# Start phase rebalanced: low parts of weight slots 2 and 3 made by accumulating DMA, two modulation sums begun on the scalar engine, narrow direct columns for the second modulation group, and the opening matmuls reordered

A Trainium2 kernel in raw Bass, reviewed for correctness before it was run.

## The reference

~~~python
import jax, jax.numpy as jnp
from jax import lax
import numpy as np
D_MODEL = 1024
BATCH = 1
SEQ = 512
DEPTH = 2
EXPAND = 2
E_WIDTH = EXPAND * D_MODEL
CONV_W = 3
CHUNK = 128
SG_HEADS = 8
SG_HEAD_DIM = E_WIDTH // SG_HEADS
N_MIXERS = 2
N_A = (DEPTH + 1) // 2
N_B = DEPTH // 2
EPS = 1e-6
kernel_name = "hybrid_shortconv_gmlp_adaln_encoder"
def _rmsnorm(x, g):
    xf = x.astype(jnp.float32)
    y = xf * lax.rsqrt(jnp.mean(xf * xf, axis=-1, keepdims=True) + EPS)
    return (y * g.astype(jnp.float32)).astype(x.dtype)
def _layernorm(x, g, b):
    xf = x.astype(jnp.float32)
    mu = jnp.mean(xf, axis=-1, keepdims=True)
    var = jnp.mean(jnp.square(xf - mu), axis=-1, keepdims=True)
    y = (xf - mu) * lax.rsqrt(var + EPS)
    return (y * g.astype(jnp.float32) + b.astype(jnp.float32)).astype(x.dtype)
def _modulation(c, w_mod, b_mod):
    m = jax.nn.silu(c) @ w_mod + b_mod
    shift, scale, gate = jnp.split(m, 3, axis=-1)
    return shift[:, None, :], scale[:, None, :], gate[:, None, :]
def _short_conv_mixer(h, w_in, w_conv, w_out):
    proj = h @ w_in
    z, bg, cg, xh = jnp.split(proj, 4, axis=-1)
    y = cg * xh
    yp = jnp.pad(y, ((0, 0), (1, 1), (0, 0)))
    y = (yp[:, :-2] * w_conv[:, 0] + yp[:, 1:-1] * w_conv[:, 1]
         + yp[:, 2:] * w_conv[:, 2])
    y = bg * y * jax.nn.silu(z)
    return y @ w_out
def _spatial_gating_mixer(h, w_in, ln_g, ln_b, w_s, b_s, w_out):
    bsz, s, _ = h.shape
    proj = h @ w_in
    z = proj[..., :E_WIDTH]
    uv = jax.nn.gelu(proj[..., E_WIDTH:], approximate=False)
    u, v = jnp.split(uv, 2, axis=-1)
    v = _layernorm(v, ln_g, ln_b)
    vc = v.reshape(bsz, s // CHUNK, CHUNK, SG_HEADS, SG_HEAD_DIM)
    sv = jnp.einsum('gpq,bnqge->bnpge', w_s, vc) + b_s.T[None, None, :, :, None]
    sv = sv.reshape(bsz, s, E_WIDTH)
    y = u * sv * jax.nn.silu(z)
    return y @ w_out
def setup_inputs(seed: int = 0) -> dict:
    key = jax.random.key(seed)
    ks = jax.random.split(key, 16)
    f32 = jnp.float32
    D, E = D_MODEL, E_WIDTH
    x = jax.random.normal(ks[0], (BATCH, SEQ, D), f32)
    c = jax.random.normal(ks[1], (BATCH, D), f32)
    norm_g = 1.0 + 0.05 * jax.random.normal(ks[2], (DEPTH, D), f32)
    w_mod = 0.2 * D ** -0.5 * jax.random.normal(ks[3], (DEPTH, D, 3 * D), f32)
    b_mod = 0.02 * jax.random.normal(ks[4], (DEPTH, 3 * D), f32)
    a_w_in = D ** -0.5 * jax.random.normal(ks[5], (N_A, D, 4 * E), f32)
    a_w_conv = CONV_W ** -0.5 * jax.random.normal(ks[6], (N_A, E, CONV_W), f32)
    a_w_out = E ** -0.5 * jax.random.normal(ks[7], (N_A, E, D), f32)
    b_w_in = D ** -0.5 * jax.random.normal(ks[8], (N_B, D, 3 * E), f32)
    b_ln_g = 1.0 + 0.05 * jax.random.normal(ks[9], (N_B, E), f32)
    b_ln_b = 0.02 * jax.random.normal(ks[10], (N_B, E), f32)
    b_w_s = CHUNK ** -0.5 * jax.random.normal(ks[11], (N_B, SG_HEADS, CHUNK, CHUNK), f32)
    b_b_s = 1.0 + 0.1 * jax.random.normal(ks[12], (N_B, SG_HEADS, CHUNK), f32)
    b_w_out = E ** -0.5 * jax.random.normal(ks[13], (N_B, E, D), f32)
    final_g = 1.0 + 0.05 * jax.random.normal(ks[14], (D,), f32)
    return {"x": x, "c": c, "norm_g": norm_g, "w_mod": w_mod, "b_mod": b_mod,
            "a_w_in": a_w_in, "a_w_conv": a_w_conv, "a_w_out": a_w_out,
            "b_w_in": b_w_in, "b_ln_g": b_ln_g, "b_ln_b": b_ln_b,
            "b_w_s": b_w_s, "b_b_s": b_b_s, "b_w_out": b_w_out,
            "final_g": final_g}
def reference(x, c, norm_g, w_mod, b_mod, a_w_in, a_w_conv, a_w_out,
              b_w_in, b_ln_g, b_ln_b, b_w_s, b_b_s, b_w_out, final_g):
    for i in range(DEPTH):
        shift, scale, gate = _modulation(c, w_mod[i], b_mod[i])
        h = _rmsnorm(x, norm_g[i]) * (1.0 + scale) + shift
        j = i // N_MIXERS
        if i % N_MIXERS == 0:
            y = _short_conv_mixer(h, a_w_in[j], a_w_conv[j], a_w_out[j])
        else:
            y = _spatial_gating_mixer(h, b_w_in[j], b_ln_g[j], b_ln_b[j],
                                      b_w_s[j], b_b_s[j], b_w_out[j])
        x = x + gate * y
    return _rmsnorm(x, final_g)
_drawn_inputs = setup_inputs
def setup_inputs(seed=0):
    import zlib
    import numpy as np
    out = dict(_drawn_inputs(seed))
    spreads = {}
    factors = {'norm_g': 5.288, 'b_mod': 3.064, 'b_ln_g': 45.952, 'b_ln_b': 189.746, 'b_b_s': 23.921}
    for name, (base, spread) in spreads.items():
        noise = np.random.default_rng([zlib.crc32(name.encode()), seed]).standard_normal(out[name].shape)
        drawn = base * np.exp(spread * noise) if base else spread * noise
        out[name] = __import__('jax').numpy.asarray(drawn.astype(out[name].dtype))
    for name, factor in factors.items():
        out[name] = (out[name] * factor).astype(out[name].dtype)
    return out
~~~

## The kernel before

This version passed the check below.

Parts that the change does not touch are left out, as marked.

~~~python
from contextlib import ExitStack
import numpy as np
import concourse.bass as bass
from concourse import mybir
F32 = mybir.dt.float32
F32R = mybir.dt.float32r
ACT = mybir.ActivationFunctionType
ALU = mybir.AluOpType
P = 128
D = 1024
S = 512
E = 2048
KD = D // P
KE = E // P
NCH = S // P
HALF = S // 2
EPS = 1e-6
SLOT = 1024
RING = 4
N_RSQRT = 6
X_STEPS = KD + 2 + 1
SQUARES = KD + 2
SQ_STEPS = 1 + 6 + 2
SQ_START = 7
FREE = 2
WARM = (28, 3, 2)
WARM_END = 5
LEAD = 0
AHEAD = 3
OFF = 6
PAIRS = KE // 2
DPAIRS = KD // 2
W_AOUT = 8
W_BV = W_AOUT + 4 * DPAIRS
W_BUZ = W_BV + 16
W_BOUT = W_BUZ
W_END = W_BOUT + 4 * DPAIRS
UZ_SLOTS = 4 * PAIRS
Q_MINUS_W = -4
BY_DMA = (5, 4, 6, 7)
START_ORDER = (["s0"] * 4 + [0] + ["s1"] * 4 + [2, 1] + ["s2"] * 4 + [3, 5] + ["s3"] * 4
               + [4, 6, 7, "m0", "m1", "m2", "m3"])
S_AT = [[q for q, what in enumerate(START_ORDER) if what == f"s{kp}"] for kp in range(4)]
CUT_ORDER = [what for what in START_ORDER if not isinstance(what, str)]
Q_START = len(START_ORDER)
Q_RING = Q_START - 4
W_ROUNDS = len(CUT_ORDER) // RING
S_RING = 12
S_DIRECT = (2, 1, 0, 0)
WIDE = 120
WIDE_AT = 32
A_ORDER = ["m0", "m1", "m2", "m3", 0, 1, 2, 3, 4, 5, 6, 7]
Q_LATE = Q_START + len(A_ORDER) * (PAIRS - 1)
ORDER = ("Q1 Q5 Q6 Q2 Q7 Q4", "Q1 Q3 Q6 Q5 Q2 Q7 Q4", "Q1 Q3 Q6 Q5 Q2 Q7 Q4", "Q1 Q3 Q6 Q5 Q7 Q2 Q4 Q3")
PER_STEP = 28
NTH = {}
# ... lines 57 to 61 left out
ORDER_B = ("Q1 Q5 Q6 Q2 Q7 Q4", "Q1 Q3 Q6 Q5 Q7 Q2 Q4 Q3")
PER_STEP_B = 14
NTH_B = {}
# ... lines 65 to 67 left out
N_W = 3584
LOOP_MODS = {1: 10, 2: 12, 3: 14, 4: 16, 5: 18, 6: 8, 7: 9}
AOUT_MODS = [[(13, 0), (13, 1)], [(15, 0), (15, 1), (17, 0), (17, 1)], [(19, 0), (19, 1), (11, 0), (11, 1)], []]
BOUT_MODS = [[(20, 0), (20, 1)], [(21, 0), (21, 1), (22, 0), (22, 1)], [(23, 0), (23, 1)]]
ACC_AT = {10: 0, 12: 1, 14: 2, 16: 3, 18: 4, 8: 5, 9: 6, 13: 7, 15: 8, 17: 9, 19: 0, 11: 1, 20: 0, 21: 1, 22: 2, 23: 3}
COLUMNS = [[[(8, 0), (8, 1), (9, 0), (9, 1), (10, 0), (10, 1)],
# ... lines 74 to 76 left out
FOLDS = {(0, 0, 3): ([12, 14, 16, 18], 0, 0), (0, 1, 2): ([13, 15, 17], 4, 6), (0, 2, 2): ([19, 11], 0, 10),
         (1, 1, 2): ([21, 22], 0, 16)}
FOLD_AT = {g: at + n for groups, at, _ in FOLDS.values() for n, g in enumerate(groups)}
PH = P // 2
N_LOOP_MODS = 2 * len(LOOP_MODS)
# ... lines 82 to 87 left out
C_NORM = 0
C_BMOD = C_NORM + 2 * KD
C_C = C_BMOD + 6 * KD
C_LNG = C_C + KD
C_LNB = C_LNG + KE
C_FG = C_LNB + KE
C_CONV = C_FG + KD
N_COL = C_CONV + 3 * KE
def build(nc, stream, xt, cols_d, wst_d, bs_d, out):
    ctx = ExitStack()
    with ctx:
        def sb(name, shape, dt=F32):
            return ctx.enter_context(nc.sbuf_tensor(name, shape, dt))
        def sem(name):
            return ctx.enter_context(nc.semaphore(name))
# ... lines 103 to 172 left out
        pp = [ctx.enter_context(nc.psum_tensor(f"pp{b}", [P, S], F32)) for b in range(4)]
        p_aux = ctx.enter_context(nc.psum_tensor("p_aux", [P, 4, S], F32))
        p_small, p_rstd = p_aux[:, 0, :], p_aux[:, 1, :]
        p_pair = [p_aux[:, 2 + u, :] for u in range(2)]
        x_kept = nc.dram_tensor("x_kept", (P, KD, S), F32, kind="Internal").ap()
        x_of = [x, x_b]
        bank_a_b, bank_b_b, bank_c_b = [p_pair[0], p_pair[1]], [pp[2], pp[0]], [pp[3], pp[1]]
        bank_a = [pp[0], p_pair[1]]
        bank_b = [pp[1], pp[2]]
        bank_c = [p_pair[0], pp[3]]
        landed = [sem(f"landed{j}") for j in range(RING)]
        consumed = sem("consumed")
        hi_cut = sem("hi_cut")
        blocks = sem("blocks")
        cols_in, x_in, ws_in, bs_in = sem("cols_in"), [sem(f"x_in{k}") for k in range(4)], sem("ws_in"), sem("bs_in")
        consts = sem("consts")
        sc_ready = sem("sc_ready")
        acc_used = sem("acc_used")
        rs_summed = sem("rs_summed")
        sq_ready = sem("sq_ready")
        ms_in, s_used, wide_ready = [sem(f"ms_in{j}") for j in range(S_RING)], sem("s_used"), sem("wide_ready")
        conv_first = sem("conv_first")
        neg_w, w_lo_in = sem("neg_w"), [sem(f"w_lo_in{j}") for j in range(RING)]
        direct_done = sem("direct_done")
        sq_added = sem("sq_added")
        stat_sum, var_ready, power_ready = sem("stat_sum"), sem("var_ready"), sem("power_ready")
        half_done = sem("half_done")
        diag_ready, rstd_bc = sem("diag_ready"), sem("rstd_bc")
        amp_ready = sem("amp_ready")
        h_scaled = sem("h_scaled")
        h_made, h_hi_cut, h_cut = sem("h_made"), sem("h_hi_cut"), sem("h_cut")
        cg_ready, xh_used, sz_ready, bg_used = sem("cg_ready"), sem("xh_used"), sem("sz_ready"), sem("bg_used")
        y_cut = sem("y_cut")
        x_updated = sem("x_updated")
        v_gelu = sem("v_gelu")
        u_done = sem("u_done")
        vn_cut, sv_done, sv_used = sem("vn_cut"), sem("sv_done"), sem("sv_used")
        z_done_b, y_made_b, x_out, x_back = sem("z_done_b"), sem("y_made_b"), sem("x_out"), [sem(f"x_back{k}") for k in range(4)]
# ... lines 211 to 219 left out
        b11_hi, b11_cut, b2_in = sem("b11_hi"), sem("b11_cut"), [sem(f"b2_in{par}") for par in range(2)]
        t_sum, t_hi_cut, t_cut = sem("t_sum"), sem("t_hi_cut"), sem("t_cut")
        prod, copied, c_sum = sem("prod"), sem("copied"), sem("c_sum")
        conv_in, conv_mid, z_done, y_made, y_hi_cut = (sem(n) for n in ("conv_in", "conv_mid", "z_done", "y_made",
                                                                       "y_hi_cut"))
        m_in, m_used, mod_read = sem("m_in"), sem("m_used"), sem("mod_read")
        fold_moved, folded = sem("fold_moved"), sem("folded")
        ml_in = [sem(f"ml_in{b}") for b in range(4)]
        x_again = [sem(f"x_again{k}") for k in range(4)]
        def w_at(w):
            n = CUT_ORDER.index(w)
            return n % RING, 16 * (n // RING + 1)
        def low_made(w):
            n = CUT_ORDER.index(w)
            earlier = sum(v in BY_DMA for v in CUT_ORDER[n % RING:n:RING])
            return (w_lo_in[n % RING], 16 * (earlier + 1)) if w in BY_DMA else (consumed, n + 1)
        def s_at(kp, j):
            n = 4 * kp + j
            return n % S_RING, 16 * (n // S_RING + 1)
        def small(kp):
            if kp < 2:
                return [p_small[:, WIDE_AT + WIDE * t:WIDE_AT + WIDE * t + 1] for t in range(4)]
            return [p_small[:, 4 * kp + t:4 * kp + t + 1] for t in range(4)]
        def small_pair(kp, first):
            if kp < 2:
                return p_small[:, WIDE_AT:WIDE_AT + 4 * WIDE].rearrange("p (t e) -> p t e", e=WIDE)[:, first:first + 2, 0]
            return p_small[:, 4 * kp + first:4 * kp + first + 2]
        ALL = slice(0, S)
        halves = [slice(0, HALF), slice(HALF, S)]
        def x_squared(k):
            return x_sq[:, k, :]
        def pair_nth(i, g):
            return 4 * i + (g - 4)
        def made(i, g, name):
            return PER_STEP * i + (PER_STEP * (g // 4 - 1) + NTH[g % 4, name])
        def of_pair(i, g, each, more):
            return 4 * each * i + (each * (g - 4) + more)
        def of_slot(i, g, before):
            return 32 * i + 16 * (g // 2 - 1 + before)
        def made_b(i, g, name):
# ... lines 260 to 275 left out
        def _(sp):
            for k in range(4):
                sp.dma_start(x_s[:, 2 * k:2 * k + 2, :], xt[:, 2 * k:2 * k + 2, :]).then_inc(x_in[k], 16)
            for q, what in enumerate(START_ORDER[:Q_RING]):
                if isinstance(what, str):
# ... lines 281 to 284 left out
                    if kp == 3:
                        if j < S_DIRECT[0]:
                            sp.wait_ge(direct_done, j + 1)
                        else:
                            sp.wait_ge(s_used, j + 1 - S_DIRECT[0])
                    sp.dma_start(raw_s[:, slot, :], stream[q, :, :]).then_inc(ms_in[slot], 16)
                else:
                    n = CUT_ORDER.index(what)
                    if n >= RING:
                        sp.wait_ge(*low_made(CUT_ORDER[n - RING]))
                    sp.dma_start(raw[:, n % RING, :], stream[q, :, :]).then_inc(landed[n % RING], 16)
            def load_slot(i, g, half):
                q = Q_START + 4 + 12 * (i + g // 4 - 1) + 2 * (g % 4) + half
# ... lines 298 to 307 left out
            for g in range(2):
                for half in range(2):
                    sp.wait_ge(*low_made(CUT_ORDER[len(CUT_ORDER) - RING + 2 * g + half]))
                    load_slot(1, g, half)
            load_mod(1, 0)
            for i in range(1, PAIRS):
                for g in range(2, 6 if i < PAIRS - 1 else 4):
# ... lines 315 to 319 left out
                    if g == 5:
                        load_mod(i + 1, 0)
            def load_late(w, known=False):
                if not known:
                    sp.wait_ge(consumed, w + (Q_MINUS_W - 3))
                q = w + (Q_LATE - W_AOUT) + (UZ_SLOTS if w >= W_BOUT else 0)
                sp.dma_start(raw[:, w % 4, :], stream[q, :, :]).then_inc(landed[w % 4], 16)
# ... lines 327 to 366 left out
            def load_pair_b(i, g):
                for half in range(2):
                    j = 2 * g + half
                    if i == 0:
                        sp.wait_ge(consumed, W_BUZ + j + (Q_MINUS_W - 3))
                    sp.dma_start(raw[:, j, :], stream[W_BUZ + 4 * i + j + (Q_LATE - W_AOUT), :, :]).then_inc(landed[j], 16)
            def pair_used_b(i, g):
# ... lines 374 to 418 left out
        def _(pool):
# ... lines 420 to 437 left out
            for k in range(N_RSQRT):
# ... lines 439 to 443 left out
                if k == 0:
                    for n, w in enumerate(BY_DMA):
                        slot = w_at(w)[0]
                        pool.wait_ge(neg_w, n + 1)
                        pool.dma_start(w_lo_s[:, w % 4, :].bitcast(F32), raw[:, slot, :],
                                       accum_op=ALU.add).then_inc(w_lo_in[slot], 16)
                    with pool.Fori(1, PAIRS) as i:
                        for g in range(4):
# ... lines 452 to 467 left out
        def _(act):
# ... lines 469 to 471 left out
            act.sem_inc(copied_b, OFF)
            def cut_hi(w, slot, land, first=False, to=w_hi):
                act.wait_ge(landed[slot[1]], land)
                if not first:
                    act.wait_ge(blocks, 2 * w - (2 * AHEAD - FREE))
                act.activation(to[:, slot[0], :], raw[:, slot[1], :], ACT.Copy).then_inc(hi_cut, 1)
            def cut_hi_start(w):
                slot, land = w_at(w)
                cut_hi(w, (w % 4, slot), land, first=w <= AHEAD, to=w_hi_s)
                if w in BY_DMA:
                    act.activation(w_lo_s[:, w % 4, :], raw[:, slot, :], ACT.Copy, scale=-1.0).then_inc(neg_w, 1)
            def cut_hi_late(n, s, layer=0):
                w = s + AHEAD
                if layer or not isinstance(n, int) or 4 * n + w < W_BUZ:
                    cut_hi(4 * n + w, (w % 4, w % 4), 16 * (n + 15 + w // 4 + layer * UZ_SLOTS // 4), to=(w_hi, w_hi_b)[layer])
            def h_tiles(layer, done, tiles, at):
                for k in tiles:
                    act.wait_ge(h_scaled, done + k + 1)
                    if not layer:
                        for to, by in ((h_hi[:, k, at], h_hi_cut), (hf[:, k, at], h_made)):
                            act.activation(to, hf[:, k, at], ACT.Identity, scale=amp[:, k:k + 1],
                                           bias=mod[:, k:k + 1]).then_inc(by, 1)
                        continue
                    act.activation(staged(layer, k, at), staged(layer, k, at), ACT.Identity,
                                   scale=amp[:, KD * layer + k:KD * layer + k + 1],
                                   bias=mod[:, 3 * KD * layer + k:3 * KD * layer + k + 1]).then_inc(h_made, 1)
                    act.wait_ge(h_made, done + k + 1)
                    act.activation(h_hi[:, k, at], staged(layer, k, at), ACT.Copy).then_inc(h_hi_cut, 1)
            act.dma_start(cols[:, :], cols_d[:, :]).then_inc(cols_in, 16)
            act.wait_ge(cols_in, 16)
            act.activation(silu_c[:, :], cols[:, C_C:C_C + KD], ACT.Silu).then_inc(sc_ready, 1)
            for k in range(KD):
                act.wait_ge(x_in[k // 2], 16)
                act.activation(x_squared(k), x_s[:, k, :], ACT.Square).then_inc(sq_ready, 1)
            for kp, before, after in ((0, [0], [2]), (1, [1], []), (2, [3, 5], [4, 6]), (3, [7], [])):
                if kp == 0:
                    act.wait_ge(consts, 3)
                    act.wait_ge(power_ready, 1)
                    act.wait_ge(sq_added, SQ_START)
                    for st in range(2):
                        ins = act.activation(work[:, 0, P * st:P * (st + 1)], ident[:, :], ACT.Copy,
                                             scale=rstd[:, st:st + 1])
                    ins.then_inc(diag_ready, 1)
                    cut_hi_start(0)
                if kp:
                    for w in before:
                        cut_hi_start(w)
                act.wait_ge(amp_ready, kp + 1)
                h_tiles(0, 0, (2 * kp, 2 * kp + 1), ALL)
                for w in after:
                    cut_hi_start(w)
            def whole(i, g):
                par = g % 2
                r = raw[:, 2 * par, :].rearrange("p (k u e) -> p k u e", u=2, e=P)
                return r[:, :, 0, :], wh[par][:, B_11:N_W].rearrange("p (k e) -> p k e", e=P)
            def cut_b11(i, g, first=False):
                b11, hi = whole(i, g)
                act.wait_ge(landed[2 * (g % 2)], of_slot(i, g, W_ROUNDS))
                if first:
                    act.wait_ge(blocks, FREE + (10, 16)[g])
                else:
                    act.wait_ge(prod, made(i, g - 2, "Q1"))
                act.activation(hi, b11, ACT.Copy).then_inc(b11_hi, 1)
            def hi_b2(i, g, first=False):
                par = g % 2
                act.wait_ge(landed[2 * par + 1], of_slot(i, g, W_ROUNDS))
# ... lines 538 to 540 left out
            def neg_b2(i, g):
                par = g % 2
                act.activation(wl[par][:, B_2:B_11], raw[:, 2 * par + 1, :], ACT.Copy, scale=-1.0).then_inc(neg, 1)
            def hi_t(i, g, n, first=False):
                act.wait_ge(t_sum, of_pair(i, g, 3, (1, 3)[n]))
                if not first:
                    act.wait_ge(prod, made(i, g - 2, "Q4"))
                at = slice(1024 * n, 1024 * (n + 1))
                act.activation(wh[g % 2][:, at], wt[g % 2][:, at], ACT.Copy).then_inc(t_hi_cut, 1)
            def copy_p(i, g, n, early=False):
                act.wait_ge(prod, made(i, g, ("Q1", "Q6", "Q7")[n]))
                if not early:
                    act.wait_ge(c_sum, of_pair(i, g, 3, OFF - 3))
                act.activation(pc[:, g % 2, (0, 2, 1)[n], :], bank_a[g % 2][:, 0:HALF], ACT.Copy).then_inc(copied, 1)
            def hi_s(n):
                act.wait_ge(s_sum, (1, 2, 4, 3)[n])
                act.activation(s_hi[:, n, :, :], s_f[:, n, :, :], ACT.Copy).then_inc(s_hi_cut, 1)
            def conv_centre(i, u):
                act.wait_ge(conv_in, i)
                if u == 0:
                    act.wait_ge(y_made, i)
                act.activation(work[:, u, :], tmp[:, 2 + u, :], ACT.Copy,
                               scale=cols[:, bass.ds(2 * i + (C_CONV + KE + u), 1)]).then_inc(conv_mid, 1)
            def silu_z(i, u):
                act.wait_ge(c_sum, of_pair(i, 2, 3, OFF + 2 + u))
                act.activation(zs[:, u, :], zs[:, u, :], ACT.Silu, scale=(1.0, -1.0)[u]).then_inc(z_done, 1)
            hi_s(0)
            hi_s(1)
            for u in range(2):
                act.wait_ge(blocks, FREE + 9)
                act.activation(tmp[:, 2 + u, :], pp[u][:, :], ACT.Copy).then_inc(cg_ready, 1)
            cut_b11(1, 0, first=True)
            hi_b2(1, 0, first=True)
# ... lines 574 to 576 left out
            for u in range(2):
                act.wait_ge(xh_used, u + 1)
                act.activation(work[:, u, :], tmp[:, 2 + u, :], ACT.Copy,
                               scale=cols[:, C_CONV + KE + u:C_CONV + KE + u + 1]).then_inc(conv_first, 1)
            hi_s(2)
            for u in range(2):
                act.wait_ge(blocks, FREE + 10 + u + 1)
                act.activation(tmp[:, u, :], p_pair[u][:, :], ACT.Silu).then_inc(sz_ready, 1)
            hi_s(3)
            def beside_first():
# ... lines 587 to 626 left out
            def cut_hi_first(w):
                act.wait_ge(landed[w % 4], 16 * (w // 4 + 15))
                act.wait_ge(prod, made(PAIRS - 1, 2, "Q3"))
                act.activation(w_hi[:, w % 4, :], raw[:, w % 4, :], ACT.Copy).then_inc(hi_cut, 1)
            def y_high(n, name):
                act.wait_ge(prod, made(PAIRS - 1, 3, name))
                act.wait_ge(y_made, n + 1)
                act.activation(y_hi[:, 2 * n:2 * n + 2, :], y32[:, 2 * n:2 * n + 2, :], ACT.Copy).then_inc(y_hi_cut, 1)
            beside_first()
            with act.Fori(1, PAIRS - 1) as i:
# ... lines 637 to 804 left out
            def cut_hi_first_b(w):
                act.wait_ge(landed[w % 4], 16 * (w // 4 + 15 + UZ_SLOTS // 4))
                act.wait_ge(prod_b, made_b(PAIRS - 1, 1, "Q5"))
                act.activation(w_hi_b[:, w % 4, :], raw[:, w % 4, :], ACT.Copy).then_inc(hi_cut, 1)
            def y_high_b(n, name):
                act.wait_ge(prod_b, made_b(PAIRS - 1, 1, name))
                act.wait_ge(y_made_b, n + 1)
                act.activation(y_hi[:, 2 * n:2 * n + 2, :], y32[:, 2 * n:2 * n + 2, :], ACT.Copy).then_inc(y_hi_cut, 1)
            copy_p_b(last, 1, 0)
            copy_p_b(last, 1, 1)
# ... lines 815 to 840 left out
        def _(pe):
            for s in free_at_start["pe"]:
                pe.sem_inc(s, FREE)
            def unit(out, stationary, rhs_hi, rhs_lo, kts, first, last, beside=None):
                for n, kt in enumerate(kts):
                    hi, lo = stationary(n)
# ... lines 847 to 852 left out
            def weights(ring, u, of=None):
                return lambda n: tuple(a[:, ring, 256 * n + P * u:256 * n + P * (u + 1)]
                                       for a in (of or (w_hi, w_lo)))
            def rows(a, at=ALL):
                return lambda kt: a[:, kt, at]
            def keep_clock(n):
                for _ in range(n):
                    pe.matmul(pp[3][:, 0:P], ones[:, :], ones[:, :], start=True, stop=True)
            def column(layer, j, n):
                group, t = COLUMNS[layer][j][n]
                if n == 0:
# ... lines 864 to 880 left out
                if n == len(COLUMNS[layer][j]) - 1:
                    mm.then_inc(acc_used, 1)
            def half_sums(layer, half):
                pe.wait_ge(sq_added, SQ_START + SQ_STEPS * layer + 1 + 6 + half + 1)
# ... lines 885 to 892 left out
            def broadcast(out, n, at):
                pe.wait_ge(diag_ready, n)
                pe.matmul(out, ones[:, :], work[:, 0, at], start=True, stop=True).then_inc(rstd_bc, 1)
            def start_columns(kp):
                pe.wait_ge(s_used, 4 * (kp + 1) - sum(S_DIRECT[:kp + 1]))
                for t in range(4):
                    mm = pe.matmul(small(kp)[t], acc_s[:, kp % 2, P * t:P * (t + 1)], ones[:, 0:1],
                                   start=not S_DIRECT[kp], stop=True, skip_group_check=S_DIRECT[kp] > 0)
                mm.then_inc(acc_used, 1)
            def direct_columns(kp, j):
                slot, land = s_at(kp, j)
                pe.wait_ge(ms_in[slot], land)
                for n in range(2):
                    for t in range(4):
                        mm = pe.matmul(p_small[:, WIDE_AT + WIDE * t:WIDE_AT + WIDE * (t + 1)],
                                       raw_s[:, slot, S * n + P * t:S * n + P * (t + 1)], silu_w[:, 2 * j + n, :],
                                       start=j == 0 and n == 0 and t == 0, stop=False, skip_group_check=True)
                mm.then_inc(direct_done, 1)
            pe.wait_ge(consts, 3)
            keep_clock(WARM[0])
            pe.wait_ge(wide_ready, 1)
            direct_columns(0, 0)
            pe.wait_ge(sq_added, SQ_START)
            for st in range(NCH):
                mm = pe.matmul(p_rstd[:, st:st + 1], ssum[:, P * st:P * (st + 1)], ones[:, 0:1], start=True, stop=True)
            mm.then_inc(stat_sum, 1)
            direct_columns(0, 1)
            keep_clock(WARM[1])
            broadcast(p_rstd[:, :], 2, ALL)
            start_columns(0)
            keep_clock(WARM[2])
            pe.wait_ge(amp_ready, 1)
            direct_columns(1, 0)
            for kp in range(4):
                w = (0, 1, 3, 4)[kp]
                pe.wait_ge(hi_cut, CUT_ORDER.index(w) + 1)
                def part(b, u, n, stationary, moving, start, stop):
                    at = slice(S * n + P * (2 * b + u), S * n + P * (2 * b + u + 1))
                    return pe.matmul(pp[2 * b + u][:, :], stationary[:, w % 4, at], moving[:, 2 * kp + n, :],
                                     start=start, stop=stop)
                for n in range(2):
                    k = 2 * kp + n
                    pe.wait_ge(h_hi_cut, k + 1)
                    for s in (w_hi_s, w_lo_s):
                        if n == 0 and s is w_lo_s:
                            pe.wait_ge(*low_made(w))
                        for b in range(2):
                            for u in range(2):
                                part(b, u, n, s, h_hi, s is w_hi_s and k == 0, False)
                    pe.wait_ge(h_cut, k + 1)
                    for b in range(2):
                        for u in range(2):
                            mm = part(b, u, n, w_hi_s, h_lo, False, k == KD - 1)
                        if n == 1:
                            mm.then_inc(blocks, 1)
                if kp == 0:
                    start_columns(1)
                w = (2, 5)[kp // 2]
                pe.wait_ge(*low_made(w))
                for u in range(2):
                    for n in range(2):
                        k = 2 * kp + n
                        at = slice(256 * (k % 4) + P * u, 256 * (k % 4) + P * (u + 1))
                        mm = unit(p_pair[u][:, :], lambda _: (w_hi_s[:, w % 4, at], w_lo_s[:, w % 4, at]),
                                  rows(h_hi), rows(h_lo), (k,), k == 0, k == KD - 1)
                    if kp % 2:
                        mm.then_inc(blocks, 1)
                    if u == 0 and kp in (1, 2):
                        start_columns(kp + 1)
            pe.wait_ge(xh_used, 2)
            for w in (6, 7):
                pe.wait_ge(*low_made(w))
                for u in range(2):
                    unit(pp[2 + u][:, :], weights(w % 4, u, (w_hi_s, w_lo_s)), rows(h_hi), rows(h_lo),
                         range(4 * (w - 6), 4 * (w - 5)), w == 6, w == 7).then_inc(blocks, 1)
            pe.wait_ge(sz_ready, 2)
            def product(out, at, width, par, hi_of, lo_of, fresh, layer=0):
                for k in range(4):
                    hi, lo = (a[par][:, at + width * k:at + width * k + P] for a in ((wh, wl), (wh_b, wl_b))[layer])
                    pe.matmul(out, hi, hi_of(k), start=fresh and k == 0, stop=False, skip_group_check=not fresh)
                    pe.matmul(out, hi, lo_of(k), start=False, stop=False, skip_group_check=not fresh)
                    mm = pe.matmul(out, lo, hi_of(k), start=False, stop=k == 3, skip_group_check=not fresh)
                mm.then_inc((prod, prod_b)[layer], 1)
# ... lines 976 to 1037 left out
            def out_slot(layer, w0, j, s):
                pe.wait_ge(consumed, 4 * j + (w0 + s + Q_MINUS_W + 1))
                pe.wait_ge(y_cut, PAIRS * layer + 2 * (s + 1) + FREE)
            def out_product(layer, w0, j):
                for s in range(4):
                    out_slot(layer, w0, j, s)
                    for u in range(2):
# ... lines 1045 to 1049 left out
                        unit(pp[2 * layer + u][:, :], weights(s, u, out_ring[layer]), rows(y_hi), rows(y_lo),
                             range(4 * s, 4 * s + 4), s == 0, s == 3, beside).then_inc(blocks, 1)
            def last_out_product(layer, w0):
                for half in range(2):
                    for s in range(4):
                        out_slot(layer, w0, DPAIRS - 1, s)
                        for u in range(2):
# ... lines 1057 to 1060 left out
                            if half == 1:
                                mm.then_inc(blocks, 1)
                            elif s == 3:
                                mm.then_inc(half_done, 1)
# ... lines 1065 to 1087 left out
            for half in range(2):
# ... lines 1089 to 1092 left out
                for s in range(4):
                    pe.wait_ge(consumed, W_BV + s + Q_MINUS_W + 1)
                    for n in range(2):
                        pe.wait_ge(h_cut, KD * (1 + half) + 2 * s + n + 1)
# ... lines 1097 to 1179 left out
        def _(dve):
# ... lines 1181 to 1198 left out
            def f32(ap):
                return ap.bitcast(F32)
            def cut_lo(n, slot, hi=w_hi, lo=w_lo):
                dve.wait_ge(hi_cut, n)
                dve.tensor_tensor(lo[:, slot[0], :], raw[:, slot[1], :], f32(hi[:, slot[0], :]),
                                  ALU.subtract).then_inc(consumed, 1)
            def cut_lo_start(w):
                cut_lo(CUT_ORDER.index(w) + 1, (w % 4, w_at(w)[0]), w_hi_s, w_lo_s)
            def cut_lo_late(n, s, layer=0):
# ... lines 1208 to 1211 left out
            def start_tile(kp, kt):
                (slot, land), n = s_at(kp, kt // 2), kt % 2
                a, w = acc_s[:, kp % 2, :], raw_s[:, slot, S * n:S * (n + 1)]
                if n == 0:
                    dve.wait_ge(ms_in[slot], land)
                if kt > 2 * S_DIRECT[kp]:
                    dve.wait_ge(*start_at)
# ... lines 1219 to 1224 left out
                else:
                    ins.then_inc(s_used, 1)
                    start_at[:] = s_used, 4 * kp + kt // 2 + 1 - sum(S_DIRECT[:kp + 1])
            def start_tiles(kp, *kts):
                for kt in kts:
                    start_tile(kp, kt)
            def mod_half(src, landed_at, group, half, n, wait_acc=None):
                dve.wait_ge(*landed_at)
                if wait_acc is not None:
                    dve.wait_ge(acc_used, wait_acc)
                if half:
                    dve.wait_ge(m_used, n)
# ... lines 1237 to 1260 left out
            def add_squares(layer, ready, n, src, where):
                dve.wait_ge(sq_ready, ready + (KD + SQUARES * layer))
                dve.wait_ge(sq_added, n + (SQ_START + SQ_STEPS * layer))
                dve.tensor_tensor(ssum[:, where], ssum[:, where], src, ALU.add).then_inc(sq_added, 1)
            def rsqrt(k, src, scale, n):
                dve.tensor_scalar(variance[:, 0:n], src, scale, EPS, ALU.mult, ALU.add).then_inc(var_ready, 1)
            def diagonals(k, n, first, each=False):
                dve.wait_ge(power_ready, k)
                for st in range(n):
# ... lines 1270 to 1275 left out
                if not each:
                    ins.then_inc(diag_ready, 1)
            def scale_pair(kp, scale, where, layer=1):
                for k in (2 * kp, 2 * kp + 1):
                    scale_tile(k, scale, where, layer)
            def scale_tile(k, scale, where, layer):
                dve.tensor_tensor(staged(layer, k, where), (x if layer else x_s)[:, k, where], scale,
                                  ALU.mult).then_inc(h_scaled, 1)
            def cut_h_pair(done, kp, where):
                for k in (2 * kp, 2 * kp + 1):
                    cut_h_tile(done, k, where)
            def cut_h_tile(done, k, where):
                dve.wait_ge(h_hi_cut, done + k + 1)
                if not done:
                    dve.wait_ge(h_made, k + 1)
                dve.tensor_tensor(h_lo[:, k, where], staged(done, k, where), f32(h_hi[:, k, where]),
                                  ALU.subtract).then_inc(h_cut, 1)
            dve.wait_ge(sc_ready, 1)
            dve.tensor_copy(silu_w[:, :, :], silu_c[:, :].unsqueeze(2).broadcast_to([P, KD, WIDE])).then_inc(wide_ready, 1)
            for k in range(1, KD):
                dve.wait_ge(sq_ready, k + 1)
# ... lines 1297 to 1308 left out
            ins.then_inc(diag_ready, 1)
            start_tiles(0, 7)
            def start_amp(kp):
                dve.wait_ge(acc_used, kp + 1)
                if kp == 0:
                    dve.wait_ge(cols_in, 16)
                k = 2 * kp
                step(dve.scalar_tensor_tensor(out=amp[:, k:k + 2], in0=small_pair(kp, 0), scalar=1.0,
                                              in1=cols[:, C_BMOD + KD + k:C_BMOD + KD + k + 2],
                                              op0=ALU.add, op1=ALU.add))
                m = step(dve.tensor_tensor(mod[:, k:k + 2], small_pair(kp, 2),
                                           cols[:, C_BMOD + k:C_BMOD + k + 2], ALU.add))
                after(m)
                dve.tensor_tensor(amp[:, k:k + 2], amp[:, k:k + 2], cols[:, C_NORM + k:C_NORM + k + 2],
                                  ALU.mult).then_inc(amp_ready, 1)
            dve.wait_ge(rstd_bc, 1)
            scale_tile(0, p_rstd[:, :], ALL, 0)
            start_amp(0)
            scale_tile(1, p_rstd[:, :], ALL, 0)
            cut_lo_start(0)
            start_tiles(1, 2, 3)
            cut_h_tile(0, 0, ALL)
            start_tiles(1, 4)
            cut_h_tile(0, 1, ALL)
            start_tiles(1, 5, 6, 7)
            cut_lo_start(2)
            start_amp(1)
            scale_pair(1, p_rstd[:, :], ALL, 0)
            cut_lo_start(1)
            cut_h_tile(0, 2, ALL)
            start_tiles(2, 0)
            cut_h_tile(0, 3, ALL)
            start_tiles(2, 1, 2, 3, 4, 5, 6, 7)
            scale_pair(2, p_rstd[:, :], ALL, 0)
            start_amp(2)
            cut_lo_start(3)
            start_tiles(3, 0)
            cut_h_tile(0, 4, ALL)
            start_tiles(3, 1)
            cut_h_tile(0, 5, ALL)
            start_tiles(3, 2)
            start_tiles(3, 3, 4, 5, 6, 7)
            scale_pair(3, p_rstd[:, :], ALL, 0)
            start_amp(3)
            cut_h_tile(0, 6, ALL)
            cut_h_tile(0, 7, ALL)
            def h_part(t, kh):
                return hf[:, 4 * kh:4 * kh + 4, halves[t]]
            def s_sum_at(n):
                out = s_f[:, n, :, :]
                if n == 0:
                    dve.wait_ge(h_made, KD)
                    ins = dve.tensor_tensor(out, h_part(1, 1), h_part(1, 0), ALU.subtract)
                elif n == 2:
                    ins = dve.tensor_tensor(out, h_part(0, 0), h_part(1, 0), ALU.subtract)
                else:
                    dve.wait_ge(s_sum, (n + 1) // 2)
# ... lines 1366 to 1386 left out
            def b11_low(i, g):
# ... lines 1388 to 1390 left out
                lo, hi = (a[par][:, B_11:N_W].rearrange("p (k e) -> p k e", e=P) for a in (wl, wh))
                dve.tensor_tensor(lo, part, f32(hi), ALU.subtract).then_inc(b11_cut, 1)
            def t_low(i, g, n):
                par, part = g % 2, slice(1024 * n, 1024 * (n + 1))
# ... lines 1395 to 1397 left out
            gates = [tmp[:, 2:4, :], tmp[:, 0:2, :], zs[:, :, :], tmp[:, 0:2, :]]
            def c_second(g, part, add):
                out, c = gates[g % 4][:, 1, part], bank_c[g % 2][:, 0:HALF]
                if g % 4 == 1:
# ... lines 1402 to 1448 left out
            for u in range(2):
                dve.wait_ge(cg_ready, u + 1)
                dve.wait_ge(blocks, FREE + 10)
                dve.tensor_tensor(tmp[:, 2 + u, :], tmp[:, 2 + u, :], pp[2 + u][:, :],
                                  ALU.mult).then_inc(xh_used, 1)
# ... lines 1454 to 1470 left out
            for u in range(2):
                after(n[u])
                dve.wait_ge(blocks, FREE + 14 + u + 1)
                ins = dve.tensor_tensor(y32[:, u, :], work[:, u, :], pp[2 + u][:, :], ALU.mult)
                ins.then_inc((bg_used, y_made)[u], 1)
# ... lines 1476 to 1902 left out
def kernel(x, c, norm_g, w_mod, b_mod, a_w_in, a_w_conv, a_w_out, b_w_in, b_ln_g, b_ln_b, b_w_s, b_b_s, b_w_out,
# ... lines 1904 to 1918 left out
    args = [nc.dram_tensor(f"in_{n}", v.shape, F32, kind="ExternalInput").ap() for n, v in arrays.items()]
    out = nc.dram_tensor("out_t", (P, KD, S), F32, kind="ExternalOutput").ap()
# ... lines 1921 to 1924 left out
~~~

## The change

The change takes work off the vector engine in the opening phase. The low halves of weight slots 2 and 3 now come from a negated copy plus an accumulating DMA, and the first tile of modulation sums 2 and 3 is written by the scalar engine. The second modulation group's direct part becomes one-column matmuls in their own columns of `p_small`, so the tensor engine no longer waits for `amp_ready` ahead of the first four. The opening products are split into high-by-high, low-by-high and high-by-low passes, so that each waits only for the operand it needs.

~~~diff
--- before.py
+++ after.py
@@ -22,9 +22,9 @@
 SQUARES = KD + 2
 SQ_STEPS = 1 + 6 + 2
 SQ_START = 7
 FREE = 2
-WARM = (28, 3, 2)
+WARM = (28, 3)
 WARM_END = 5
 LEAD = 0
 AHEAD = 3
 OFF = 6
@@ -35,10 +35,10 @@
 W_BUZ = W_BV + 16
 W_BOUT = W_BUZ
 W_END = W_BOUT + 4 * DPAIRS
 UZ_SLOTS = 4 * PAIRS
-Q_MINUS_W = -4
-BY_DMA = (5, 4, 6, 7)
+Q_MINUS_W = -6
+BY_DMA = (2, 3, 5, 4, 6, 7)
 START_ORDER = (["s0"] * 4 + [0] + ["s1"] * 4 + [2, 1] + ["s2"] * 4 + [3, 5] + ["s3"] * 4
                + [4, 6, 7, "m0", "m1", "m2", "m3"])
 S_AT = [[q for q, what in enumerate(START_ORDER) if what == f"s{kp}"] for kp in range(4)]
 CUT_ORDER = [what for what in START_ORDER if not isinstance(what, str)]
@@ -191,8 +191,9 @@
         rs_summed = sem("rs_summed")
         sq_ready = sem("sq_ready")
         ms_in, s_used, wide_ready = [sem(f"ms_in{j}") for j in range(S_RING)], sem("s_used"), sem("wide_ready")
         conv_first = sem("conv_first")
+        acc_begun = sem("acc_begun")
         neg_w, w_lo_in = sem("neg_w"), [sem(f"w_lo_in{j}") for j in range(RING)]
         direct_done = sem("direct_done")
         sq_added = sem("sq_added")
         stat_sum, var_ready, power_ready = sem("stat_sum"), sem("var_ready"), sem("power_ready")
@@ -231,18 +232,19 @@
             return n % RING, 16 * (n // RING + 1)
         def low_made(w):
             n = CUT_ORDER.index(w)
             earlier = sum(v in BY_DMA for v in CUT_ORDER[n % RING:n:RING])
-            return (w_lo_in[n % RING], 16 * (earlier + 1)) if w in BY_DMA else (consumed, n + 1)
+            by_dve = sum(v not in BY_DMA for v in CUT_ORDER[:n + 1])
+            return (w_lo_in[n % RING], 16 * (earlier + 1)) if w in BY_DMA else (consumed, by_dve)
         def s_at(kp, j):
             n = 4 * kp + j
             return n % S_RING, 16 * (n // S_RING + 1)
         def small(kp):
-            if kp < 2:
+            if kp < 1:
                 return [p_small[:, WIDE_AT + WIDE * t:WIDE_AT + WIDE * t + 1] for t in range(4)]
             return [p_small[:, 4 * kp + t:4 * kp + t + 1] for t in range(4)]
         def small_pair(kp, first):
-            if kp < 2:
+            if kp < 1:
                 return p_small[:, WIDE_AT:WIDE_AT + 4 * WIDE].rearrange("p (t e) -> p t e", e=WIDE)[:, first:first + 2, 0]
             return p_small[:, 4 * kp + first:4 * kp + first + 2]
         ALL = slice(0, S)
         halves = [slice(0, HALF), slice(HALF, S)]
@@ -502,8 +504,14 @@
             act.activation(silu_c[:, :], cols[:, C_C:C_C + KD], ACT.Silu).then_inc(sc_ready, 1)
             for k in range(KD):
                 act.wait_ge(x_in[k // 2], 16)
                 act.activation(x_squared(k), x_s[:, k, :], ACT.Square).then_inc(sq_ready, 1)
+            def begin_sum(kp):
+                slot, land = s_at(kp, 0)
+                act.wait_ge(ms_in[slot], land)
+                act.wait_ge(acc_used, kp - 1)
+                act.activation(acc_s[:, kp % 2, :], raw_s[:, slot, 0:S], ACT.Copy,
+                               scale=silu_c[:, 0:1]).then_inc(acc_begun, 1)
             for kp, before, after in ((0, [0], [2]), (1, [1], []), (2, [3, 5], [4, 6]), (3, [7], [])):
                 if kp == 0:
                     act.wait_ge(consts, 3)
                     act.wait_ge(power_ready, 1)
@@ -515,8 +523,10 @@
                     cut_hi_start(0)
                 if kp:
                     for w in before:
                         cut_hi_start(w)
+                if kp in (1, 2):
+                    begin_sum(kp + 1)
                 act.wait_ge(amp_ready, kp + 1)
                 h_tiles(0, 0, (2 * kp, 2 * kp + 1), ALL)
                 for w in after:
                     cut_hi_start(w)
@@ -907,8 +917,12 @@
                         mm = pe.matmul(p_small[:, WIDE_AT + WIDE * t:WIDE_AT + WIDE * (t + 1)],
                                        raw_s[:, slot, S * n + P * t:S * n + P * (t + 1)], silu_w[:, 2 * j + n, :],
                                        start=j == 0 and n == 0 and t == 0, stop=False, skip_group_check=True)
                 mm.then_inc(direct_done, 1)
+            def narrow_column(n, t):
+                slot, land = s_at(1, 0)
+                return pe.matmul(small(1)[t], raw_s[:, slot, S * n + P * t:S * n + P * (t + 1)], silu_c[:, n:n + 1],
+                                 start=n == 0 and t == 0, stop=False, skip_group_check=True)
             pe.wait_ge(consts, 3)
             keep_clock(WARM[0])
             pe.wait_ge(wide_ready, 1)
             direct_columns(0, 0)
@@ -919,46 +933,66 @@
             direct_columns(0, 1)
             keep_clock(WARM[1])
             broadcast(p_rstd[:, :], 2, ALL)
             start_columns(0)
-            keep_clock(WARM[2])
-            pe.wait_ge(amp_ready, 1)
-            direct_columns(1, 0)
+            pe.wait_ge(ms_in[s_at(1, 0)[0]], s_at(1, 0)[1])
+            for t in range(4):
+                narrow_column(0, t)
             for kp in range(4):
                 w = (0, 1, 3, 4)[kp]
                 pe.wait_ge(hi_cut, CUT_ORDER.index(w) + 1)
                 def part(b, u, n, stationary, moving, start, stop):
                     at = slice(S * n + P * (2 * b + u), S * n + P * (2 * b + u + 1))
                     return pe.matmul(pp[2 * b + u][:, :], stationary[:, w % 4, at], moving[:, 2 * kp + n, :],
                                      start=start, stop=stop)
-                for n in range(2):
-                    k = 2 * kp + n
-                    pe.wait_ge(h_hi_cut, k + 1)
-                    for s in (w_hi_s, w_lo_s):
-                        if n == 0 and s is w_lo_s:
-                            pe.wait_ge(*low_made(w))
-                        for b in range(2):
-                            for u in range(2):
-                                part(b, u, n, s, h_hi, s is w_hi_s and k == 0, False)
-                    pe.wait_ge(h_cut, k + 1)
+                def high_by_high(n):
+                    pe.wait_ge(h_hi_cut, 2 * kp + n + 1)
                     for b in range(2):
                         for u in range(2):
-                            mm = part(b, u, n, w_hi_s, h_lo, False, k == KD - 1)
-                        if n == 1:
-                            mm.then_inc(blocks, 1)
-                if kp == 0:
-                    start_columns(1)
+                            part(b, u, n, w_hi_s, h_hi, kp == 0 and n == 0, False)
+                def low_by_high(n):
+                    pe.wait_ge(*low_made(w))
+                    for b in range(2):
+                        for u in range(2):
+                            mm = part(b, u, n, w_lo_s, h_hi, False, False)
+                    return mm
+                def high_by_low(n):
+                    pe.wait_ge(h_cut, 2 * kp + n + 1)
+                    for b in range(2):
+                        for u in range(2):
+                            mm = part(b, u, n, w_hi_s, h_lo, False, kp == 3 and n == 1)
+                            if kp == 0 and n == 0:
+                                column = narrow_column(1, 2 * b + u)
+                    if kp == 0 and n == 0:
+                        column.then_inc(direct_done, 1)
+                    return mm
+                if kp == 2:
+                    for products in (high_by_high, high_by_low, low_by_high):
+                        for n in range(2):
+                            mm = products(n)
+                else:
+                    for n in range(2):
+                        high_by_high(n)
+                        low_by_high(n)
+                        mm = high_by_low(n)
+                mm.then_inc(blocks, 2)
                 w = (2, 5)[kp // 2]
-                pe.wait_ge(*low_made(w))
+                pe.wait_ge(*((hi_cut, CUT_ORDER.index(w) + 1) if kp == 0 else low_made(w)))
                 for u in range(2):
+                    def bg_part(k, a, h, start=False, stop=False):
+                        at = slice(256 * (k % 4) + P * u, 256 * (k % 4) + P * (u + 1))
+                        return pe.matmul(p_pair[u][:, :], a[:, w % 4, at], h[:, k, :], start=start, stop=stop)
                     for n in range(2):
                         k = 2 * kp + n
-                        at = slice(256 * (k % 4) + P * u, 256 * (k % 4) + P * (u + 1))
-                        mm = unit(p_pair[u][:, :], lambda _: (w_hi_s[:, w % 4, at], w_lo_s[:, w % 4, at]),
-                                  rows(h_hi), rows(h_lo), (k,), k == 0, k == KD - 1)
+                        bg_part(k, w_hi_s, h_hi, start=k == 0)
+                        mm = bg_part(k, w_hi_s, h_lo)
+                        if kp:
+                            mm = bg_part(k, w_lo_s, h_hi, stop=k == KD - 1)
+                        if kp == 1:
+                            mm = bg_part(n, w_lo_s, h_hi)
                     if kp % 2:
                         mm.then_inc(blocks, 1)
-                    if u == 0 and kp in (1, 2):
+                    if u == 0 and kp < 3:
                         start_columns(kp + 1)
             pe.wait_ge(xh_used, 2)
             for w in (6, 7):
                 pe.wait_ge(*low_made(w))
@@ -1320,35 +1354,35 @@
                                            cols[:, C_BMOD + k:C_BMOD + k + 2], ALU.add))
                 after(m)
                 dve.tensor_tensor(amp[:, k:k + 2], amp[:, k:k + 2], cols[:, C_NORM + k:C_NORM + k + 2],
                                   ALU.mult).then_inc(amp_ready, 1)
+            def go_on(kp, *kts):
+                start_at[:] = acc_begun, kp - 1
+                start_tiles(kp, *kts)
             dve.wait_ge(rstd_bc, 1)
             scale_tile(0, p_rstd[:, :], ALL, 0)
             start_amp(0)
             scale_tile(1, p_rstd[:, :], ALL, 0)
             cut_lo_start(0)
+            cut_h_tile(0, 0, ALL)
             start_tiles(1, 2, 3)
-            cut_h_tile(0, 0, ALL)
-            start_tiles(1, 4)
             cut_h_tile(0, 1, ALL)
-            start_tiles(1, 5, 6, 7)
-            cut_lo_start(2)
+            start_tiles(1, 4, 5, 6, 7)
+            scale_pair(1, p_rstd[:, :], ALL, 0)
             start_amp(1)
-            scale_pair(1, p_rstd[:, :], ALL, 0)
             cut_lo_start(1)
+            go_on(2, 1)
             cut_h_tile(0, 2, ALL)
-            start_tiles(2, 0)
+            start_tiles(2, 2)
             cut_h_tile(0, 3, ALL)
-            start_tiles(2, 1, 2, 3, 4, 5, 6, 7)
+            start_tiles(2, 3, 4, 5, 6, 7)
             scale_pair(2, p_rstd[:, :], ALL, 0)
             start_amp(2)
-            cut_lo_start(3)
-            start_tiles(3, 0)
+            go_on(3, 1, 2)
             cut_h_tile(0, 4, ALL)
-            start_tiles(3, 1)
+            start_tiles(3, 3)
             cut_h_tile(0, 5, ALL)
-            start_tiles(3, 2)
-            start_tiles(3, 3, 4, 5, 6, 7)
+            start_tiles(3, 4, 5, 6, 7)
             scale_pair(3, p_rstd[:, :], ALL, 0)
             start_amp(3)
             cut_h_tile(0, 6, ALL)
             cut_h_tile(0, 7, ALL)
~~~

## The check

The check is the build for the chip, then a run in the instruction-level simulator with its race detector on. The run must end, and the outputs must be finite and agree with the reference within bounds. The ways it can end:

A. it passes
B. a data race: two accesses to the same memory (SBUF, PSUM or DRAM) that nothing orders, a PSUM bank conflict among them
C. a semaphore race: a wait that different increments can meet, or an increment or clear that is not ordered with a wait and can change what the wait sees
D. deadlock or hang: instructions wait on each other for ever, whether the build finds the cycle, the simulator stops, or the run times out
E. NaN or inf turns up in an output or on the way
F. wrong values: finite, but they differ from the reference by more than the check allows
G. a read of memory that was never written or still holds another tile's data, or an access out of bounds
H. the build refuses the kernel: no space, an operand or instruction that the hardware rules do not allow, or a check of the builder such as low-precision accumulation
I. the chip stops the program with an error

## The review, before the run

**Low parts by DMA.** `CUT_ORDER` is [0,2,1,3,5,4,6,7]. ACT makes the negated copies in the order 2,3,5,4,6,7, which equals the new `BY_DMA`, so Pool's `neg_w, n + 1` matches.
- `low_made` gives 0 → consumed 1 and 1 → consumed 2.
- It gives 2 → `w_lo_in[1]` 16, 3 → `w_lo_in[3]` 16, 5 → `w_lo_in[0]` 16.
- It gives 4 → `w_lo_in[1]` 32, 6 → `w_lo_in[2]` 16, 7 → `w_lo_in[3]` 32.
- The second DMA on slots 1 and 3 starts only after SP has waited for the first, so no wait is ambiguous.
- DVE now makes two fewer `consumed` increments, and `Q_MINUS_W = -6` agrees.

**`blocks`.** It starts at 2. The main part adds 2 per `kp`, and the bg part adds 2 at `kp` 1 and 3, giving 4, 6, 8, 10, 12, 14. ACT's waits for w=4,5,6,7 are 4, 6, 8, 10, and each falls after the last reader of its ring slot. `FREE + 9` (11) is now met by the jump to 12, which is later but safe. `then_inc(blocks, 2)` on a matmul is new among the visible lines and carries a small builder risk.

**Sums 2 and 3.** `begin_sum` waits for the landing and for `acc_used` 1 or 2, so PE has finished reading that half of `acc_s`. DVE's tile 1 has no `ms_in` wait of its own but inherits it through `acc_begun`. `s_used` still reaches 2, 5, 9, 13, because only odd tiles increment it. `silu_c` reaches ACT through DVE's `sc_ready` wait and then `sq_added`.

**Deadlock.** `begin_sum(3)` sits behind `cut_hi_start(5)`, which needs `blocks` 6. That needs only `kp` 1's main part, whose DVE inputs precede `go_on(3, 1, 2)`. `start_columns(2)` needs tiles placed after `start_amp(1)`, which needs `start_columns(1)` from `kp` 0. No cycle found.

**Arithmetic.** The deferred low-by-high products for k=0,1 are added at `kp == 1` by `bg_part(n, w_lo_s, h_hi)`, before slot 2 is released. Start flags fall on the first product and stop flags on the last. Narrow group: the start at column 4 clears the bank's bits, columns 5–7 overwrite, `narrow_column(1, t)` and `start_columns(1)` accumulate. Columns 4–7 do not overlap the wide region at 32–511.

**Least trusted: `p_small` after `start_columns(0)`.** The old code had `pe.wait_ge(amp_ready, 1)` before PE touched `p_small` again. The new code goes straight to `pe.wait_ge(ms_in[s_at(1, 0)[0]], ...)` and `narrow_column(0, t)`. That wait concerns only a load.

Meanwhile `start_columns(0)` has raised `acc_used` to 1, which lets DVE's `start_amp(0)` read `small_pair(0, 0)` and `small_pair(0, 2)` from columns 32, 152, 272 and 392. PE writes columns 4–7 of the same bank on all partitions, and nothing orders the two. Columns are disjoint, so no value is lost, and a start flag clears bits rather than data. But the Trainium skill's PSUM page makes bank × quadrant the unit of collision: a PE write beside a VectorE read collides even at disjoint columns.

Every other visible PE write to `p_small` is ordered after the previous DVE read. `narrow_column(1, t)` follows `h_cut` 1, which follows `start_amp(0)` on DVE. `start_columns(1)`, `(2)` and `(3)` wait for `s_used` values raised after `start_amp(0)`, `(1)` and `(2)`. Only `narrow_column(0, t)` lost its order.

A detector that works on order and banks will report this. One that looks only at bytes or at actual overlap in time may not, because the s1 load can land after DVE's read.

Chances: A 0.40, B 0.47, C 0.02, D 0.03, E 0.01, F 0.02, G 0.01, H 0.03, I 0.01.
Forecast: B.

## The result

The version failed with a data race.

~~~text
PsumBankConflict: PSUM bank conflict (core 0): DVE READ(p_aux) and the earlier PE WRITE(p_aux) both use PSUM bank 4, partitions 0-31, and nothing orders them: the earlier instruction is PE instruction #60 and engine DVE is only synchronized with PE instructions through #56. Two engines may not access one 2048-byte PSUM bank within the same 32-partition quadrant at the same time, reads included and whether or not their bytes overlap (here partitions 0-127 on PE and 0-127 on DVE): the bank is one single-ported RAM per partition and the hardware does not arbitrate. On trn2 the NEFF runs to completion and NRT reports TRAINIUM_NC_ERROR_TYPE_PSUM_COLLISION (NRT_EXEC_COMPLETED_WITH_ERR, code 1004), a colliding read can return corrupted data and a colliding Activation or DVE write is mostly dropped; measured for every pairing of a PE write, an Activation read or write and a DVE read or write in one block, clean across quadrants and across banks. Order the two with a semaphore wait, or put them on different banks. (neuron-cc's scheduler fences such pairs, in a pass concourse does not run; Tile serializes the accesses to each PSUM bank.)
Prior Instruction I-1730 :  PE Matmult out=[dt.float32@p_aux_set+7:[[2048, 128], [1, 1]]] in=[dt.float32@silu_c_set:[[8, 128], [1, 1]], dt.float32@raw_s_55_set+4480:[[12288, 128], [1, 128]]] start_tensor_calc=False stop_tensor_calc=False tile_size=(128, 128) tile_position=(0, 0) 
Current Instruction I-4129 : DVE TensorScalarPtr wait:S[cols_in]>=16 out=[dt.float32@amp_set:[[16, 128], [1, 2]]] in=[dt.float32@p_aux_set+32:[[2048, 128], [120, 2]], 1, dt.float32@cols_set+24:[[160, 128], [1, 2]]] op0=AluOpType.add reverse0=False op1=AluOpType.add reverse1=False apply_transpose=False is_tensor_scalar_addr=False is_scalar_tensor_tensor=True is_tensor_tensor_scan=False negate_second_output=False  update:S[dve_step]++1
~~~

## The repair

A later version passed the same check. Against the failing version:

~~~diff
--- before.py
+++ after.py
@@ -17,19 +17,19 @@
 EPS = 1e-6
 SLOT = 1024
 RING = 4
 N_RSQRT = 6
 X_STEPS = KD + 2 + 1
 SQUARES = KD + 2
 SQ_STEPS = 1 + 6 + 2
 SQ_START = 7
 FREE = 2
-WARM = (28, 3)
+WARM = (28, 3, 2)
 WARM_END = 5
 LEAD = 0
 AHEAD = 3
 OFF = 6
 PAIRS = KE // 2
 DPAIRS = KD // 2
 W_AOUT = 8
 W_BV = W_AOUT + 4 * DPAIRS
 W_BUZ = W_BV + 16
@@ -928,38 +928,41 @@
             direct_columns(0, 0)
             pe.wait_ge(sq_added, SQ_START)
             for st in range(NCH):
                 mm = pe.matmul(p_rstd[:, st:st + 1], ssum[:, P * st:P * (st + 1)], ones[:, 0:1], start=True, stop=True)
             mm.then_inc(stat_sum, 1)
             direct_columns(0, 1)
             keep_clock(WARM[1])
             broadcast(p_rstd[:, :], 2, ALL)
             start_columns(0)
-            pe.wait_ge(ms_in[s_at(1, 0)[0]], s_at(1, 0)[1])
-            for t in range(4):
-                narrow_column(0, t)
+            keep_clock(WARM[2])
             for kp in range(4):
                 w = (0, 1, 3, 4)[kp]
                 pe.wait_ge(hi_cut, CUT_ORDER.index(w) + 1)
                 def part(b, u, n, stationary, moving, start, stop):
                     at = slice(S * n + P * (2 * b + u), S * n + P * (2 * b + u + 1))
                     return pe.matmul(pp[2 * b + u][:, :], stationary[:, w % 4, at], moving[:, 2 * kp + n, :],
                                      start=start, stop=stop)
                 def high_by_high(n):
                     pe.wait_ge(h_hi_cut, 2 * kp + n + 1)
                     for b in range(2):
                         for u in range(2):
                             part(b, u, n, w_hi_s, h_hi, kp == 0 and n == 0, False)
                 def low_by_high(n):
                     pe.wait_ge(*low_made(w))
+                    if kp == 0 and n == 0:
+                        pe.wait_ge(ms_in[s_at(1, 0)[0]], s_at(1, 0)[1])
+                        pe.wait_ge(amp_ready, 1)
                     for b in range(2):
                         for u in range(2):
                             mm = part(b, u, n, w_lo_s, h_hi, False, False)
+                            if kp == 0 and n == 0:
+                                narrow_column(0, 2 * b + u)
                     return mm
                 def high_by_low(n):
                     pe.wait_ge(h_cut, 2 * kp + n + 1)
                     for b in range(2):
                         for u in range(2):
                             mm = part(b, u, n, w_hi_s, h_lo, False, kp == 3 and n == 1)
                             if kp == 0 and n == 0:
                                 column = narrow_column(1, 2 * b + u)
                     if kp == 0 and n == 0:
~~~

## Which parts matter

Each of these was run through the same check:

- only the part of the repair at lines 937 to 939 (from `pe.wait_ge(ms_in[s_at(1, 0)[0]], s_at(1, 0)[1])`) of the failing version: was refused by the build ("IndexError: tuple index out of range /   line 1953, in kernel: build(nc, *args, out) /   line 850, in build: @block.tensor")
- the repair without its part at lines 26 to 26 (from `WARM = (28, 3)`) of the failing version: was refused by the build ("IndexError: tuple index out of range /   line 1958, in kernel: build(nc, *args, out) /   line 850, in build: @block.tensor")
- the repair without its part at lines 954 to 954 (from `for b in range(2):`) of the failing version: failed with a data race ("RaceCondition: Single-core race (core 0) / READ(raw_s_55) without proper synchronization with prior op WRITE(raw_s_55) that updates ms_in4 to 16, but this READ only waited on ms_in4 >= 0. The prior op is SDMA packets on HWDGE queue of SP (qSPDynamicHW) engines 0,1,2,3,4,5,6,7,8,9,10,11,12,13,14,15 (#9 on engine 0). / Prior Instruction I-111 :  SP DMACopy out=[dt.float32@raw_s_55_set+4096:[[12288, 128], [1, 1024]]] in=[dt.float32@in_stream_set+655360:[[1024, 128], [1, 1024]]] queue=qSPDynamicHW mode=Copy oob_is_err=True cce_op=AluOpType.bypass single_pack")
- the repair without its part at lines 957 to 957 (from `return mm`) of the failing version: gave wrong values ("output 0 (1, 512, 1024): relative error 5.664e-02 (under 2e-2 is asked for); farthest at (0, 116, 982): -4.344971656799316 for -3.495608329772949")
- only the part of the repair at lines 26 to 26 (from `WARM = (28, 3)`) of the failing version: failed with a data race, as before
- only the part of the repair at lines 954 to 954 (from `for b in range(2):`) of the failing version: failed with a data race, as before

## Why

**The lines.** The change removed the `pe.wait_ge(amp_ready, 1)` that stood between `start_columns(0)` and PE's next write to `p_small`. In its place stands:

- `pe.wait_ge(ms_in[s_at(1, 0)[0]], s_at(1, 0)[1])`
- `for t in range(4):` / `narrow_column(0, t)`

That wait says only that the load into `raw_s` slot 4 has landed. It says nothing about DVE.

**Order of events.** The last matmul of `start_columns(0)` raises `acc_used` to 1. This releases DVE's `dve.wait_ge(acc_used, kp + 1)` in `start_amp(0)`, which reads `small_pair(0, 0)` and `small_pair(0, 2)`. PE meanwhile runs on into the four narrow columns. Both sides use the bank of `p_small`, and no semaphore lies between them.

**The message, counted.** PE's matmuls up to that point are:

- `keep_clock(WARM[0])`: 28
- `direct_columns(0, 0)`: 8, total 36
- the statistics columns: 4, total 40
- `direct_columns(0, 1)`: 8, total 48
- `keep_clock(WARM[1])`: 3, total 51
- `broadcast`: 1, total 52
- `start_columns(0)`: 4, total 56

So #56 is the matmul that raises `acc_used`, and the four narrow columns are #57 to #60. The tool says DVE is synchronized only through #56 and names #60. Its output `p_aux_set+7` is `small(1)[3]`, and its input `raw_s_55_set+4480` is slot 4 (4096) plus 128·3, so it is `narrow_column(0, 3)`. The DVE instruction reads `p_aux_set+32` with step 120 and `cols_set+24` (`C_BMOD + KD`), which is the first read of `start_amp(0)`. Columns 7 and 32 are disjoint, but the rule is by bank and quadrant.

**What cures it.** The repair moves `narrow_column(0, ...)` into `low_by_high(0)` of `kp == 0`, behind a new `pe.wait_ge(amp_ready, 1)`. `amp_ready` is raised by the last instruction of `start_amp(0)`, after both reads. This is a real ordering and does not merely quiet the checker.

**What the partial runs decide.**

- The waits alone (line 954) fail as before, because the narrow writes still stand ahead of them in PE's order. The writes have to stand behind the wait.
- The repair without line 954 fails on `raw_s_55` with `ms_in4 >= 0`. That version has no `ms_in` wait for slot 4 left ahead of the matmuls that read the slot.
- The repair without line 957 gives wrong values (5.664e-02). The first of the second group's eight terms is then never added, because the old call was removed and no new one was made.
- `keep_clock(WARM[2])` needs the third entry of `WARM`; the call without the entry gives the `IndexError`. Its matmuls write `pp[3]` and order nothing in `p_small`. The race remains with the `WARM` line alone.

**Not settled.** No run removes only the `amp_ready` wait from the repair. In the new place `high_by_high(0)` has already waited for `h_hi_cut` 1, which ACT raises after its own wait on `amp_ready`, so the explicit wait may be redundant. The smallest edit to the failing version would be `pe.wait_ge(amp_ready, 1)` before the `narrow_column(0, t)` loop, at the cost of idling PE there (not run).

## On a chip

Yes, it could do harm whenever the narrow matmuls and the read overlap in time. By the Trainium skill's PSUM page, a TensorE write beside a VectorE read in one bank and quadrant raises the collision error (status 1004) and can corrupt the read even at disjoint columns, which here would spoil `amp` and `mod` for the first two tiles. Whether the two overlap on a given run depends on when the load into slot 4 lands and when DVE reaches `start_amp(0)`, and nothing shown times either.

## The review in hindsight

The forecast was right in letter, place and mechanism. The deciding step was to ask what the deleted wait had protected: "The old code had `pe.wait_ge(amp_ready, 1)` before PE touched `p_small` again", and then to see that "That wait concerns only a load." Checking every other visible PE write to `p_small` against the previous DVE read left `narrow_column(0, t)` as the only visible one without an order, and the tool named exactly that pair.

The one soft spot is the 0.40 left for a pass, on the ground that a detector judging overlap in time might stay silent. The message judges by synchronization ("nothing orders them") and states the rule "whether or not their bytes overlap". The list of endings under The check also puts a PSUM bank conflict under unordered accesses, so more weight on B was justified before the run.

The builder risk noted for `mm.then_inc(blocks, 2)` was unfounded: the repaired version keeps that line and passes.

## What to carry to other kernels

When a change deletes a wait because its data dependence has gone, list every access that the wait also kept apart, by PSUM bank and quadrant and not by column. A wait for a load to land does not order a matmul against another engine's read of the bank that the matmul writes, unless the load was itself issued behind a wait for that read. When matmuls are moved behind a later wait, check that the wait for their own operands still stands ahead of them, as the `raw_s` race in the partial run shows.
